# A change to a kernel

A Trainium2 kernel in raw Bass. Each change is traced through the code before it is run; then its result is given, and at the end why.

## The inputs

From the reference program:

~~~python
D_MODEL = 1024
BATCH = 1
SEQ = 1024
DEPTH = 2
DEC_BATCH = 1
DEC_SEQ = 32
PAST_LEN = 1024
CHUNK = 64
N_MEM = 256
NORM_EPS = 1e-6
NEG_INF = -1e30
N_EVEN = (DEPTH + 1) // 2
N_ODD = DEPTH // 2
GLA_HEADS = 4
GLA_DK = 64
GLA_DV = 128
GLA_QK = GLA_HEADS * GLA_DK
GLA_V = GLA_HEADS * GLA_DV
GLA_LR = 16
GLA_TAU = 16.0
SWA_HEADS = 8
SWA_KV_HEADS = 2
SWA_GROUP = SWA_HEADS // SWA_KV_HEADS
SWA_HD = 64
WINDOW = 128
WIN_CHUNKS = WINDOW // CHUNK
N_BUCKETS = 32
MAX_DIST = 128
AB_SIZES = (GLA_QK, GLA_QK, GLA_V, GLA_V, GLA_LR, SWA_HEADS * SWA_HD, SWA_KV_HEADS * SWA_HD, SWA_KV_HEADS * SWA_HD)
AB_SPLIT = tuple(int(s) for s in np.cumsum(AB_SIZES)[:-1])
AB_IN = int(sum(AB_SIZES))
AB_OUT = GLA_V + SWA_HEADS * SWA_HD
RW_HD = 64
RW_HEADS = D_MODEL // RW_HD
RW_DECAY_LORA = 64
RW_A_LORA = 64
RW_G_LORA = 128
RW_LN_EPS = 64e-5
X_HEADS = 4
X_HD = D_MODEL // X_HEADS
D_FF = ((8 * D_MODEL + 3 * 256 - 1) // (3 * 256)) * 256
f32 = jnp.float32
~~~

The reference program's inputs, by name, type and shape:

~~~text
x_prompt: float32 [1, 1024, 1024]
x_sample: float32 [1, 32, 1024]
cache_swa_k: float32 [1, 1, 128, 2, 64]
cache_swa_v: float32 [1, 1, 128, 2, 64]
state_gla: float32 [1, 1, 4, 64, 128]
state_rwkv: float32 [1, 1, 16, 64, 64]
state_shift: float32 [1, 1, 1024]
cache_mem_k: float32 [2, 1, 256, 4, 256]
cache_mem_v: float32 [2, 1, 256, 4, 256]
mem_prompt: float32 [1, 256, 1024]
rel_bias: float32 [32, 8]
norm_mix: float32 [2, 1024]
norm_xattn: float32 [2, 1024]
norm_ffn: float32 [2, 1024]
norm_mem: float32 [2, 1024]
norm_final: float32 [1024]
ab_w_in: float32 [1, 1024, 2320]
gla_w_a2: float32 [1, 16, 256]
gla_b_a: float32 [1, 256]
gla_onorm: float32 [1, 128]
swa_sink: float32 [1, 8]
ab_w_out: float32 [1, 1024, 1024]
rw_mu: float32 [1, 6, 1024]
rw_wr: float32 [1, 1024, 1024]
rw_wk: float32 [1, 1024, 1024]
rw_wv: float32 [1, 1024, 1024]
rw_wo: float32 [1, 1024, 1024]
rw_w0: float32 [1, 1024]
rw_w1: float32 [1, 1024, 64]
rw_w2: float32 [1, 64, 1024]
rw_a0: float32 [1, 1024]
rw_a1: float32 [1, 1024, 64]
rw_a2: float32 [1, 64, 1024]
rw_g1: float32 [1, 1024, 128]
rw_g2: float32 [1, 128, 1024]
rw_kk: float32 [1, 1024]
rw_ka: float32 [1, 1024]
rw_rk: float32 [1, 16, 64]
rw_lnx_w: float32 [1, 1024]
rw_lnx_b: float32 [1, 1024]
xa_wq: float32 [2, 1024, 1024]
xa_wk: float32 [2, 1024, 1024]
xa_wv: float32 [2, 1024, 1024]
xa_wo: float32 [2, 1024, 1024]
ffn_w1: float32 [2, 1024, 2816]
ffn_w3: float32 [2, 1024, 2816]
ffn_w2: float32 [2, 2816, 1024]
~~~

## The kernel

This version passes the check below. Parts that the changes do not touch are left out, as marked.

~~~python
from contextlib import ExitStack, contextmanager
import numpy as np
import concourse.bass as bass
from concourse import mybir
F32 = mybir.dt.float32
F32R = mybir.dt.float32r
ALU = mybir.AluOpType
ACT = mybir.ActivationFunctionType
AX = mybir.AxisListType
ds = bass.ds
P = 128
D = 1024
KT = D // P
SEQ = 1024
DEC = 32
TOK = SEQ + DEC
BLOCKS = 3
BLK = TOK // BLOCKS
C = 32
NCH = TOK // C
NPC = SEQ // C
# ... lines 22 to 25 left out
SWA_HEADS, SWA_KV, WINDOW, CHUNK = 8, 2, 128, 64
N_BUCKETS = 32
KEYS = WINDOW + CHUNK
NEG = -1e30
RH = 16
PAIRS = RH // 2
# ... lines 32 to 36 left out
EXT = WINDOW + SEQ + WINDOW + CHUNK
EXT_CACHE = WINDOW + SEQ
EXT_NEW = EXT_CACHE + WINDOW
SWA_CHUNKS = SEQ // CHUNK + 1
# ... lines 41 to 46 left out
def semaphore(nc, name):
# ... lines 48 to 60 left out
def split(nc, name, src, hi, lo, kt=KT):
    with semaphore(nc, f"{name}_highs") as highs, semaphore(nc, f"{name}_lows") as lows, nc.Block() as block:
# ... lines 63 to 74 left out
def gla_scan(nc, ps, tag, first, n, q, k, v, mask_d, dec, y, state_in, state_out, ident):
    nm, pairs, NH = f"gla{tag}", GLA_HEADS // 2, GLA_HEADS
    with ExitStack() as ctx:
        sb = lambda s, *shape: ctx.enter_context(nc.sbuf_tensor(f"{nm}_{s}", [P, *shape], F32))
        sem = lambda s: ctx.enter_context(semaphore(nc, f"{nm}_{s}"))
# ... lines 80 to 82 left out
        g, kt, vt = sb("g", 2, P), sb("kt", 2, pairs, P), sb("vt", 2, P)
        cleared, mask_in, init_in = sem("cleared"), sem("mask_in"), sem("init_in")
        kv_padded, q_padded, made = sem("kv_padded"), sem("q_padded"), sem("made")
        turned, g_out, kt_out, vt_out = sem("turned"), sem("g_out"), sem("kt_out"), sem("vt_out")
# ... lines 87 to 90 left out
        def _(sp):
            sp.dma_start(mask[:], mask_d).then_inc(mask_in, 16)
            if state_in is not None:
# ... lines 94 to 102 left out
        def _(pool):
# ... lines 104 to 106 left out
            def pad(c, i, s):
                at = ds(c * C + first * C, C)
                def heads(dst, src, done):
                    for h in range(2):
                        cols = dst[:, s].rearrange("r p (a t) -> r (p a) t", t=C)[:, h:h + 7:6, :]
                        nc.gpsimd.tensor_copy(cols, src[:, h, :, at]).then_inc(done, 1)
                pool.wait_ge(made, c + 1)
                heads(kp, k, kv_padded)
                nc.gpsimd.tensor_copy(vst[:, s], v[:, :, at]).then_inc(kv_padded, 1)
# ... lines 116 to 119 left out
        def _(pe):
            pe.sem_inc(used, 2)
            pe.sem_inc(made, 2)
            def make(c, i, s):
# ... lines 124 to 128 left out
                nc.tensor.transpose(ps[:, 2, 0:P], vst[:, s].rearrange("p h t -> p (h t)"), ident[:])\
                    .then_inc(turned, 1)
# ... lines 131 to 136 left out
            def scan(c, i, s):
# ... lines 138 to 141 left out
                for p in range(pairs):
                    mm = nc.tensor.matmul(ps[:, 4, p * P:(p + 1) * P], kt[:, s, p, :], vt[:, s, :], start=True,
# ... lines 144 to 148 left out
                nc.tensor.matmul(ps[:, 5, 0:P], vt[:, s, :], g[:, s, :], start=False, stop=True).then_inc(y_done, 1)
# ... lines 150 to 153 left out
        def _(dve):
            dve.sem_inc(g_out, 1)
            dve.wait_ge(mask_in, 16)
            if state_in is None:
# ... lines 158 to 174 left out
        def _(act):
# ... lines 176 to 178 left out
            def make(c, i, s):
                act.wait_ge(turned, c + 1)
                nc.scalar.activation(kt[:, s], ps[:, 1, 0:pairs * P].rearrange("p (a b) -> p a b", a=pairs),
                                     ACT.Copy).then_inc(kt_out, 1)
                nc.scalar.activation(vt[:, s], ps[:, 2, 0:P], ACT.Copy).then_inc(vt_out, 1)
# ... lines 184 to 188 left out
def delta_scan(nc, ps, a, ra_d, g_d, kbt_d, vt_d, tt_d, dec, y, p_out, s_out, x, x_d, ident):
    N, SLOTS = NPC + 1, 3
    with ExitStack() as ctx:
        sb = lambda s, *shape: ctx.enter_context(nc.sbuf_tensor(f"ds_{s}", [P, *shape], F32))
        sem = lambda s: ctx.enter_context(semaphore(nc, f"ds_{s}"))
        state = sb("state", 2, PAIRS, HD)
        turned = ctx.enter_context(nc.sbuf_tensor("ds_turned", [HD, 2, PAIRS, P], F32))
# ... lines 196 to 218 left out
        bank = lambda b, w=4: ps[:, b, 0:w * HD].rearrange("p (a i) -> p a i", i=HD)
        by_pair = lambda t: t.rearrange("i p (h j) -> i (p h) j", h=2)
        @block.sync
        def _(sp):
            sp.dma_start(of_head[:], a["c_heads"][1]).then_inc(heads_in, 16)
            sp.dma_start(by_pair(turned[:, 0]), a["state_rwkv"][0, 0].rearrange("h i j -> i h j")).then_inc(init_in, 16)
# ... lines 225 to 240 left out
            for n, dst in enumerate((p_out, s_out)):
                sp.dma_start(dst.rearrange("h i j -> i h j"), by_pair(turned[:, n])).then_inc(stored, 16)
# ... lines 243 to 257 left out
        def _(pe):
            pe.wait_ge(init_in, 16)
            for p in range(PAIRS):
                mm = nc.tensor.transpose(ps[:, 7, p * HD:(p + 1) * HD], turned[:, 0, p, :], ident[0:HD, 0:HD])
            mm.then_inc(init_turned, 1)
            side = (slice(0, HD), slice(HD, P))
            def z_part(q, lhs, rhs, start):
                for p in range(4 * q, 4 * q + 4):
                    at = p // 2 % 2 * HD
                    mm = nc.tensor.matmul(ps[side[p % 2], q, at:at + HD], lhs(p).rearrange("r h t -> r (h t)"), rhs(p),
                                          start=start and p < 4 * q + 2, stop=not start, skip_group_check=True)
                return mm
            def y_part(n, lhs, rhs, start):
                for p in range(PAIRS):
                    at = p // 2 * HD
                    mm = nc.tensor.matmul(ps[side[p % 2], 6 + n % 2, at:at + HD], lhs(p),
# ... lines 274 to 276 left out
            for n in range(N):
# ... lines 278 to 297 left out
                for q in range(2):
# ... lines 299 to 301 left out
                    for p in range(4 * q, 4 * q + 4):
                        for h in range(2):
                            r, at = side[p % 2], p // 2 % 2 * HD
                            mm = nc.tensor.matmul(ps[side[h], 2 + 2 * q + p % 2, at:at + HD], tt[r, l % SLOTS, h, sub, p // 2, :],
                                                  z[r, p // 2, :], start=True, stop=True)
                    mm.then_inc(u_done, 1)
                for q in range(2):
                    pe.wait_ge(u_out, 2 * n + q + 1)
                    for p in range(4 * q, 4 * q + 4):
                        for h in range(2):
                            r, at = side[h], p % 4 * HD
                            mm = nc.tensor.matmul(ps[r, 2 + 2 * q, at:at + HD], kbt[r, l % SLOTS, p, sub, :], vu[r, p, :],
# ... lines 314 to 316 left out
            pe.wait_ge(state_ready, 2 * N)
# ... lines 318 to 322 left out
        def _(dve):
# ... lines 324 to 336 left out
            for n in range(N):
# ... lines 338 to 355 left out
            for n in range(2):
                dve.wait_ge(end_turned, n + 1)
                nc.vector.tensor_copy(turned[:, n].rearrange("i (q a) j -> i q (a j)", q=2), ps[0:HD, 2 * n:2 * n + 2, :])\
                    .then_inc(end_out, 1)
        @block.scalar
        def _(act):
# ... lines 362 to 378 left out
            for n in range(N):
                if n + 1 < N:
                    open_out(n + 1)
                empty(n)
def gla_prep(nc, ab, gate, qh, kh, v, dec, keep_d, heads_d):
    with ExitStack() as ctx:
        sb = lambda s: ctx.enter_context(nc.sbuf_tensor(f"gp_{s}", [P, 2, TOK], F32))
        sem = lambda s: ctx.enter_context(semaphore(nc, f"gp_{s}"))
# ... lines 387 to 438 left out
def gla_post(nc, ps, ab, y, gain_d, ones):
    with ExitStack() as ctx:
        sb = lambda s, *shape: ctx.enter_context(nc.sbuf_tensor(f"go_{s}", [P, *shape], F32))
        sem = lambda s: ctx.enter_context(semaphore(nc, f"go_{s}"))
# ... lines 443 to 519 left out
EXT = WINDOW + SEQ + WINDOW + CHUNK
EXT_CACHE = WINDOW + SEQ
EXT_NEW = EXT_CACHE + WINDOW
SWA_CHUNKS = SEQ // CHUNK + 1
def front(nc, ps, a, o, x, h, rs, ident, ones):
    W, MT = 2 * P, NM // P
    with ExitStack() as ctx:
        sb = lambda s, *shape: ctx.enter_context(nc.sbuf_tensor(f"fr_{s}", [P, *shape], F32))
        half = lambda s, *shape: ctx.enter_context(nc.sbuf_tensor(f"fr_{s}", [P, *shape], F32R))
        sem = lambda s: ctx.enter_context(semaphore(nc, f"fr_{s}"))
# ... lines 530 to 536 left out
        turned, copied, highs, lows, products, emptied = (
            sem(s) for s in ("turned", "copied", "highs", "lows", "products", "emptied"))
# ... lines 539 to 545 left out
        N = len(units)
# ... lines 547 to 554 left out
        def _(sp):
            def load_tile(j):
                tok, src, _, _ = tiles[j]
                if j >= 2:
                    sp.wait_ge(turned, 2 * (j - 1))
# ... lines 560 to 576 left out
            for u in range(N):
                if u + 2 < len(tiles):
                    load_tile(u + 2)
                if u + 2 < N:
# ... lines 581 to 583 left out
            store(N - 1)
            for s in range(2):
                sp.wait_ge(stored[s], 16 * N // 2)
# ... lines 587 to 598 left out
        def _(pe):
            def turn(j):
                tok = tiles[j][0]
                pe.wait_ge(tile_in[j % 2], 16 * (j // 2 + 1))
                for hf in range(2):
# ... lines 604 to 609 left out
                    mm.then_inc(turned, 1)
# ... lines 611 to 643 left out
        def _(dve):
            def put(j):
                tok, _, dst, at = tiles[j]
                for hf in range(2):
                    dve.wait_ge(turned, 2 * j + hf + 1)
                    nc.vector.tensor_copy(dst[:, 4 * hf:4 * hf + 4, at:at + tok],
# ... lines 650 to 665 left out
            for u in range(N):
# ... lines 667 to 677 left out
                if u + 2 < N:
                    low(u + 2)
        @block.scalar
        def _(act):
# ... lines 682 to 705 left out
            for u in range(N):
# ... lines 707 to 731 left out
                if u + 2 < N:
                    high(u + 2)
def attend(nc, ps, name, q_d, first, n, tok, mk, mv, out, ident):
    mt = NM // P
    with ExitStack() as ctx:
        sb = lambda s, *shape: ctx.enter_context(nc.sbuf_tensor(f"{name}_{s}", [P, *shape], F32))
        sem = lambda s: ctx.enter_context(semaphore(nc, f"{name}_{s}"))
# ... lines 739 to 741 left out
        mem_in, k_turned, k_copied, used, scored, maxed, negated, exped, inverted, probs = (
            sem(s) for s in ("mem_in", "k_turned", "k_copied", "used", "scored", "maxed", "negated", "exped",
                             "inverted", "probs"))
        p_turned, p_copied, pr_free, o_done, o_out = (
            sem(s) for s in ("p_turned", "p_copied", "pr_free", "o_done", "o_out"))
# ... lines 747 to 762 left out
        def _(pe):
# ... lines 764 to 772 left out
            def scores(c, i, s):
                pe.wait_ge(q_in[s], 16 * i + 16)
                pe.wait_ge(exped, c + 1)
                for h in range(XH):
                    for d in range(2):
                        mm = nc.tensor.matmul(ps[0:tok, 2 * s + h // 2, h % 2 * NM:(h % 2 + 1) * NM],
                                              q[:, s, 2 * h + d, :], kt_[:, 2 * h + d, :],
                                              start=(d == 0), stop=(d == 1))
                mm.then_inc(scored, 1)
                pe.wait_ge(scored, c + 1)
                pe.sem_inc(used, 1)
            def values(c, i, s):
                pe.wait_ge(probs, c + 1)
                pe.wait_ge(p_copied, c + 1)
# ... lines 787 to 789 left out
                mm.then_inc(p_turned, 1)
                pe.wait_ge(p_copied, c + 2)
                pe.sem_inc(pr_free, 1)
                pe.wait_ge(vals_in, 16)
                pe.wait_ge(o_out, c + 1)
# ... lines 795 to 799 left out
                mm.then_inc(o_done, 1)
                pe.wait_ge(o_done, c + 1)
                pe.sem_inc(pt_free, 1)
            staggered(pe, n, scores, values)
        @block.vector
        def _(dve):
# ... lines 806 to 809 left out
            dve.sem_inc(o_out, 1)
            def before(c, i, s):
                dve.wait_ge(scored, c + 1)
                nc.vector.tensor_reduce(mx[0:tok, s], ps[0:tok, 2 * s:2 * s + 2, :]
                                        .rearrange("t b (h k) -> t (b h) k", h=2), AX.X, ALU.max).then_inc(maxed, 1)
                dve.wait_ge(maxed, c + 1)
                nc.vector.tensor_scalar(ng[0:tok, s], mx[0:tok, s], -(XD ** -0.5), None, ALU.mult)\
                    .then_inc(negated, 1)
            def after(c, i, s):
                dve.wait_ge(exped, c + 3)
                nc.vector.reciprocal(rc[0:tok, s], ls[0:tok, s]).then_inc(inverted, 1)
                dve.wait_ge(inverted, c + 1)
                nc.vector.tensor_tensor(pr[0:tok, s], pr[0:tok, s],
                                        rc[0:tok, s].rearrange("r (p o) -> r p o", o=1).broadcast_to([tok, XH, NM]),
                                        ALU.mult).then_inc(probs, 1)
            def put(c):
                dve.wait_ge(o_done, c + 1)
# ... lines 827 to 830 left out
                nc.vector.tensor_tensor(lo, o_, whole(hi), ALU.subtract).then_inc(o_out, 1)
            def step(c, i, s):
                before(c, i, s)
                after(c, i, s)
                put(c - 1)
            before(0, 0, 0)
            after(0, 0, 0)
# ... lines 838 to 842 left out
        def _(act):
            act.sem_inc(exped, 2)
            act.sem_inc(p_copied, 1)
            act.sem_inc(pr_free, 2)
            act.sem_inc(pt_free, 1)
            def exps(c, i, s):
                act.wait_ge(negated, c + 1)
                act.wait_ge(pr_free, c + 1)
                for h in range(XH):
                    op = nc.scalar.activation(pr[0:tok, s, h], ps[0:tok, 2 * s + h // 2, h % 2 * NM:(h % 2 + 1) * NM],
                                              ACT.Exp, bias=ng[0:tok, s, h:h + 1], scale=XD ** -0.5,
                                              accum_out=ls[0:tok, s, h:h + 1])
                op.then_inc(exped, 1)
            def turn(c):
                act.wait_ge(p_turned, c + 1)
                act.wait_ge(pt_free, c + 1)
                nc.scalar.activation(pt[:].rearrange("p (b j) t -> p b j t", b=2),
                                     ps[:, 4:6, 0:4 * tok].rearrange("p b (j t) -> p b j t", j=4), ACT.Copy)\
                    .then_inc(p_copied, 1)
            def step(c, i, s):
                turn(c - 1)
                exps(c, i, s)
            exps(0, 0, 0)
# ... lines 866 to 869 left out
class Weights:
    def __init__(self, nc, ctx, name, units, groups):
# ... lines 872 to 876 left out
        self.highs = ctx.enter_context(semaphore(nc, f"{name}_highs"))
        self.lows = ctx.enter_context(semaphore(nc, f"{name}_lows"))
# ... lines 879 to 905 left out
class Groups:
    def __init__(self, nc, ctx, name, ps, units, width=BLK, ring=2 * BLOCKS):
        self.nc, self.ps, self.width, self.ring = nc, ps, width, ring
        self.done = ctx.enter_context(semaphore(nc, f"{name}_groups"))
        self.emptied = [ctx.enter_context(semaphore(nc, f"{name}_emptied{i}")) for i in range(ring)]
# ... lines 911 to 915 left out
    def sum(self, pe, j, b, rhs, k0=0, k1=None):
        w, kt = self.weights, self.weights.units[j][1]
        k1 = k1 or kt
        at, before = self.place(j, b)
        if b == 0 and k0 == 0:
            pe.wait_ge(w.lows, j + 1)
        if before and k0 == 0:
            pe.wait_ge(self.emptied[at], before)
        bank = self.bank(j, b)
# ... lines 925 to 931 left out
    def wait_emptied(self, eng, j, b):
        at, before = self.place(j, b)
        eng.wait_ge(self.emptied[at], before + 1)
    def frees(self, op, j, b):
        return op.then_inc(self.emptied[self.place(j, b)[0]], 1)
class Rms:
    def __init__(self, nc, ctx, name, x, rs, ones, acc=None, sq=None):
        self.nc, self.x, self.rs, self.ones = nc, x, rs, ones
        sb = lambda s, *shape: ctx.enter_context(nc.sbuf_tensor(f"{name}_{s}", [P, *shape], F32))
        sem = lambda s: ctx.enter_context(semaphore(nc, f"{name}_{s}"))
        self.eps = sb("eps", 1)
        self.sq = sb("sq", 2, BLK) if sq is None else sq
        self.acc = sb("acc", TOK) if acc is None else acc
# ... lines 945 to 975 left out
        self.nc.scalar.activation(rs, bank, ACT.Ln, bias=self.eps[:], scale=1.0 / D).then_inc(self.logs, 1)
# ... lines 977 to 980 left out
class Norm(Rms):
    def __init__(self, nc, ctx, name, x, parts, gain, rs, ones):
# ... lines 983 to 985 left out
        self.gain_in, self.highs, self.lows = (ctx.enter_context(semaphore(nc, f"{name}_{s}"))
# ... lines 987 to 1090 left out
def out_and_feed(nc, ps, name, x, y2, wo, gain, w1, w3, w2, rs, ones, ahead=()):
    nf, part = DFF // P, 8
    parts = [(f0, min(part, nf - f0)) for f0 in range(0, nf, part)]
    with ExitStack() as ctx:
# ... lines 1095 to 1108 left out
        after = Rms(nc, ctx, f"{name}_after", x, rs, ones, norm.acc, norm.sq)
# ... lines 1110 to 1128 left out
        def _(pe):
# ... lines 1130 to 1145 left out
            for b in range(BLOCKS):
                after.total(pe, b, ps[:, 6 + b % 2, 0:BLK])
        @block.scalar
        def _(act):
# ... lines 1150 to 1159 left out
            for p, (f0, n) in enumerate(parts):
# ... lines 1161 to 1176 left out
                for u in range(KT):
                    weights.high(act, first[p] + 2 * n + u + 1)
                    if p == len(parts) - 1:
                        for b in range(BLOCKS):
                            groups.wait_emptied(act, first[p] + 2 * n + u, b)
                            after.square(act, u, b)
            for b in range(BLOCKS):
                after.scale(act, b, ps[:, 6 + b % 2, 0:BLK])
# ... lines 1185 to 1218 left out
        def _(pool):
            norm.set(pool)
            after.set(pool)
# ... lines 1222 to 1229 left out
            for u in range(KT):
                for b in range(BLOCKS):
                    after.add(pool, u, b)
# ... lines 1233 to 1236 left out
def after_mixer(nc, ps, a, o, x, l, split_y, wo, q_d, rs, ident, ones, ahead=()):
# ... lines 1238 to 1256 left out
def low_ranks(nc, ps, a, o, x, rs, x_d, cols, weights, parts, into, mix_d, pairones):
# ... lines 1258 to 1261 left out
    with ExitStack() as ctx:
        sb = lambda s, *shape: ctx.enter_context(nc.sbuf_tensor(f"lr_{s}", [P, *shape], F32))
        sem = lambda s: ctx.enter_context(semaphore(nc, f"lr_{s}"))
# ... lines 1265 to 1269 left out
        SLOTS = 5
# ... lines 1271 to 1283 left out
        count, before = [0] * SLOTS, []
        for n, (dst, u, b) in enumerate(tiles):
            before.append(count[n % SLOTS])
# ... lines 1287 to 1370 left out
        def _(act):
# ... lines 1372 to 1401 left out
            def put(n):
                dst, u, b = tiles[n]
                if n >= SLOTS:
                    act.wait_ge(stored[n % SLOTS], before[n])
# ... lines 1406 to 1444 left out
        def _(dve):
            def norm(b):
                for k in range(KT):
                    spans = [(b * BLK, (b + 1) * BLK, 1)] if b < BLOCKS - 1 else [(b * BLK, SEQ, 1), (SEQ, TOK, 2)]
                    for c0, c1, at in spans:
                        nc.vector.scalar_tensor_tensor(out=h[:, k, at + c0:at + c1], in0=x[:, k, c0:c1],
# ... lines 1451 to 1491 left out
        def _(pool):
# ... lines 1493 to 1495 left out
            for n, (w, there, name, lo, hi) in enumerate(((wa, 2, "w", 0, HD), (wg, 1, "g", 0, P))):
                pool.wait_ge(wa_in if w is wa else wg_in, 16 * there)
                scale(nc.gpsimd, w, 0, name, lo, hi).then_inc(mixed_w, 1)
                pool.wait_ge(mixed_w, n + 1)
                scale(nc.gpsimd, w, 1, name, lo, hi).then_inc(scaled_g if w is wg else scaled, 1)
# ... lines 1501 to 1510 left out
def tables(nc, ps, a, x, rs, groups, parts, w_d, a_d, r_d, mix_d, beta_d, ra_d, g_d, kbt_d, vt_d, lt_d, tt_d, bonus_d, dec, ident,
# ... lines 1512 to 1514 left out
    with ExitStack() as ctx:
        sb = lambda s, *shape: ctx.enter_context(nc.sbuf_tensor(f"tb_{s}", [P, *shape], F32))
        sem = lambda s: ctx.enter_context(semaphore(nc, f"tb_{s}"))
# ... lines 1518 to 1553 left out
        v_turned, vt_out, vt_stored = sem("v_turned"), sem("vt_out"), sem("vt_stored")
# ... lines 1555 to 1573 left out
        def tile_low(eng, ops, n):
            b, k = n // KT % BLOCKS, n % KT
            eng.wait_ge(part_highs, n + 1)
            at = slice(b * BLK, b * BLK + wide(b))
            ops.tensor_tensor(parts[1][:, k, at], ms[:, n % RING, 0:wide(b)], whole(parts[0][:, k, at]), ALU.subtract)\
# ... lines 1579 to 1705 left out
        def _(pe):
# ... lines 1707 to 1741 left out
            def turn(p):
                for b in range(BLOCKS):
                    groups.wait_emptied(pe, 2 * KT + p, b)
                for i in range(3):
# ... lines 1746 to 1755 left out
                    mm.then_inc(v_turned, 1)
# ... lines 1757 to 1785 left out
        def _(act):
# ... lines 1787 to 1807 left out
            def put_k(u, b):
# ... lines 1809 to 1813 left out
                for c0, c1, at in spans(b):
                    op = nc.scalar.activation(K[:, u % 2, c0:c1], bank[:, at:at + c1 - c0], ACT.Copy)
                groups.frees(op, KT + u, b)
            def put_v(u, b):
                if u == 0 and b == 0:
                    act.wait_ge(decayed, PAIRS)
                if u >= 2 and b == 0:
                    act.wait_ge(v_turned, 3 * (u - 1))
# ... lines 1822 to 1824 left out
                for c0, c1, at in spans(b):
                    op = nc.scalar.activation(V[:, u % 2, c0:c1], bank[:, at:at + c1 - c0], ACT.Copy)
# ... lines 1827 to 1865 left out
            def put_vt(p, i):
# ... lines 1867 to 1871 left out
                act.wait_ge(v_turned, 3 * p + i + 1)
# ... lines 1873 to 1875 left out
                if i == 2:
                    at = (c1 - c0) * HD
                    nc.scalar.activation(vts[0:C, c1, :], ps[0:C, 3 + i, at:at + HD], ACT.Copy)
                    nc.scalar.activation(vts[HD:HD + C, c1, :], ps[HD:HD + C, 3 + i, at:at + HD], ACT.Copy)\
# ... lines 1880 to 2064 left out
def delta_post(nc, ps, a, y, bonus_d, g_d, pairones):
    with ExitStack() as ctx:
        sb = lambda s, *shape: ctx.enter_context(nc.sbuf_tensor(f"do_{s}", [P, *shape], F32))
        sem = lambda s: ctx.enter_context(semaphore(nc, f"do_{s}"))
# ... lines 2069 to 2148 left out
def odd_layer(nc, ps, a, o, x, rs, ident, ones, mixed, cols):
# ... lines 2150 to 2153 left out
    vt_d = dram("vt", PAIRS, HD, NCH, HD)
# ... lines 2155 to 2183 left out
def finish(nc, ps, a, o, x, rs, ident):
    pieces = [(i * P, P, o["y_prompt"][0, i * P:(i + 1) * P, :]) for i in range(SEQ // P)]
    pieces.append((SEQ, DEC, o["y_sample"][0]))
    with nc.cleanup_on_exit(), ExitStack() as ctx:
# ... lines 2188 to 2190 left out
        gain_in, normed, turned, copied = (ctx.enter_context(semaphore(nc, f"fin_{s}")) for s in
                                           ("gain_in", "normed", "turned", "copied"))
# ... lines 2193 to 2203 left out
        def _(dve):
            dve.wait_ge(gain_in, 16)
            for i, (c0, tok, dst) in enumerate(pieces):
                if i >= 2:
                    dve.wait_ge(turned, 2 * i - 2)
# ... lines 2209 to 2215 left out
        def _(pe):
            for i, (c0, tok, dst) in enumerate(pieces):
                for q in range(2):
# ... lines 2219 to 2224 left out
                    mm.then_inc(turned, 1)
        @block.scalar
        def _(act):
            for i, (c0, tok, dst) in enumerate(pieces):
                if i >= 4:
                    act.wait_ge(stored[i % 4], 16 * (i // 4))
                for q in range(2):
                    act.wait_ge(turned, 2 * i + q + 1)
# ... lines 2233 to 2237 left out
def even_products(nc, ps, a, o, h, rs, ab, gate, y, ident):
    w = a["ab_w_in"][0]
    wk = w.rearrange("(k p) n -> p k n", p=P)
    table_d = nc.dram_tensor("bias_table", (SWA_HEADS, CHUNK * (KEYS + CHUNK)), F32, kind="Internal").ap()
    GLA0, NG, N = 7, 12, SWA_CHUNKS
    wide_ = KEYS + CHUNK
# ... lines 2244 to 2246 left out
    units = [(lambda dst, r=r: [(dst, wk[:, :, r:r + P])], KT) for r in (ROW_SK, ROW_SK + P)]
    units += [(lambda dst, u=u: load_sq(dst, u), KT) for u in range(4)]
    units.append((lambda dst: [(dst[:, :, 0:GLA_LR], wk[:, :, ROW_LR:ROW_LR + GLA_LR])], KT))
    units += [(lambda dst, u=u: [(dst, wk[:, :, u * P:(u + 1) * P])], KT) for u in range(NG)]
    with ExitStack() as ctx:
        sb = lambda s, *shape: ctx.enter_context(nc.sbuf_tensor(f"sw_{s}", [P, *shape], F32))
        sem = lambda s: ctx.enter_context(semaphore(nc, f"sw_{s}"))
        groups = Groups(nc, ctx, "ab", ps, units, BLK, BLOCKS)
        weights = groups.weights
        ext, q, bias, sink = sb("ext", 2, EXT), sb("q", 4, SEQ + CHUNK), sb("bias", 4, 4, KEYS), sb("sink", 4)
        vt, vt2, sc, pt, pt2 = sb("vt", 2, P), sb("vt2", 2, P), sb("sc", 2, 4, KEYS), sb("pt", 4 * P), sb("pt2", 4 * P)
        mx, ng, lsum, es, rc = (sb(s, 2, 4) for s in ("mx", "ng", "lsum", "es", "rc"))
        cache, stage, bcol = sb("cache", 2, P), sb("st", BLOCKS, BLK), sb("bcol", 2)
        rel = ctx.enter_context(nc.sbuf_tensor("rel", [N_BUCKETS, SWA_HEADS], F32))
        hot = ctx.enter_context(nc.sbuf_tensor("hot", [N_BUCKETS, wide_], F32))
        row = ctx.enter_context(nc.sbuf_tensor("bias_rows", [SWA_HEADS, wide_], F32))
        b = ctx.enter_context(nc.sbuf_tensor("gate_b", [GLA_LR, 2 * P], F32))
        low, new = y[0:GLA_LR, 0, :], y[:, 1, 0:4 * P].rearrange("p (n r) -> p n r", r=P)
        cleared, cache_in, cache_turned, cached, passed = (
            sem(s) for s in ("cleared", "cache_in", "cache_turned", "cached", "passed"))
        new_turned, new_copied, new_out = (sem(s) for s in ("new_turned", "new_copied", "new_out"))
        table_in, looked, row_set, table_out, spread, varied, sink_in, gate_in = (
            sem(s) for s in ("table_in", "looked", "row_set", "table_out", "spread", "varied", "sink_in", "gate_in"))
        gates, gate_out, gate_stored = sem("gates"), sem("gate_out"), sem("gate_stored")
        stored = [sem(f"stored{s}") for s in range(BLOCKS)]
        scored, biased, maxed, negated, exped, summed, inverted, probs = (
            sem(s) for s in ("scored", "biased", "maxed", "negated", "exped", "summed", "inverted", "probs"))
        v_turned, v_copied, p_turned, p_copied, o_done, o_out = (
            sem(s) for s in ("v_turned", "v_copied", "p_turned", "p_copied", "o_done", "o_out"))
        block = ctx.enter_context(nc.Block())
        caches, news = (a["cache_swa_k"], a["cache_swa_v"]), (o["s_swa_k"], o["s_swa_v"])
# ... lines 2278 to 2287 stand in the diff
                    (3, 1, EXT_NEW, DEC, tokens(o["s_swa_v"])[WINDOW - DEC:])]
        @block.sync
        def _(sp):
            for i in range(2):
                sp.dma_start(cache[:, i], tokens(caches[i])).then_inc(cache_in, 16)
            sp.dma_start(rel[:], a["rel_bias"]).then_inc(table_in, 16)
            sp.dma_start(hot[:], a["c_bucket"]).then_inc(table_in, 16)
            heads = a["swa_sink"].rearrange("o (k p) -> k o p", k=SWA_KV)
            for k in range(SWA_KV):
                sp.dma_start(sink[HD * k:HD * k + HD, :], heads[k].broadcast_to([HD, 4])).then_inc(sink_in, 16)
            sp.dma_start(b[:], a["gla_w_a2"][0]).then_inc(gate_in, 16)
            sp.dma_start(bcol[:], a["gla_b_a"][0].rearrange("(t p) -> p t", p=P)).then_inc(gate_in, 16)
            for i in range(2):
                sp.dma_start(tokens(news[i])[0:WINDOW - DEC], tokens(caches[i])[DEC:WINDOW]).then_inc(passed, 16)
            sp.wait_ge(row_set, 1)
            sp.dma_start(table_d.rearrange("h (i x) -> h i x", i=CHUNK),
                         row[:].rearrange("h (o x) -> h o x", o=1).broadcast_to([SWA_HEADS, CHUNK, wide_])).then_inc(table_out, 16)
            sp.wait_ge(table_out, 16)
            skewed = table_d[:, CHUNK - 1:CHUNK - 1 + CHUNK * (wide_ - 1)].rearrange("h (i x) -> i h x", i=CHUNK)
            for k in range(SWA_KV):
                sp.dma_start(bias[HD * k:HD * (k + 1), 0], skewed[:, 4 * k:4 * k + 4, 0:KEYS]).then_inc(spread, 16)
            sp.wait_ge(new_copied, 4)
            for n, _, _, tok, dst in new_rows:
                sp.dma_start(dst, new[0:tok, n]).then_inc(new_out, 16)
            def store_gate(n):
                sp.wait_ge(gate_out, n + 1)
# ... lines 2314 to 2328 left out
        def _(pool):
            nc.gpsimd.memset(ext[:, :, 0:WINDOW], 0.0).then_inc(cleared, 1)
            nc.gpsimd.memset(ext[:, :, EXT_NEW + DEC:EXT], 0.0).then_inc(cleared, 1)
            nc.gpsimd.memset(q[:, :, TOK:SEQ + CHUNK], 0.0).then_inc(cleared, 1)
        @block.tensor
        def _(pe):
            def prelude():
                pe.wait_ge(table_in, 32)
                nc.tensor.matmul(ps[0:SWA_HEADS, 3, 0:wide_], rel[:], hot[:], start=True, stop=True).then_inc(looked, 1)
                pe.wait_ge(cache_in, 32)
                for i in range(2):
                    mm = nc.tensor.transpose(ps[:, 4, i * P:(i + 1) * P], cache[:, i], ident[:])
                mm.then_inc(cache_turned, 1)
            def turn_new():
                for j in range(2):
                    groups.wait_emptied(pe, j, BLOCKS - 1)
                for n, i, c0, tok, _ in new_rows:
                    mm = nc.tensor.transpose(ps[0:tok, 5, n * P:(n + 1) * P], ext[:, i, c0:c0 + tok], ident[:])
                mm.then_inc(new_turned, 1)
            def gate_tile(n):
                u, blk = n // BLOCKS, n % BLOCKS
                pe.wait_ge(gate_in, 32)
                groups.wait_emptied(pe, 6, blk)
                if n >= BLOCKS:
# ... lines 2353 to 2360 stand in the diff
                if c == 0:
                    pe.wait_ge(cached, 1)
                    pe.wait_ge(row_set, 1)
                    pe.wait_ge(cleared, 3)
                    for blk in range(BLOCKS):
# ... lines 2366 to 2385 stand in the diff
                    pe.wait_ge(p_copied, c)
                else:
                    pe.wait_ge(gate_out, 2 * BLOCKS)
                for p in range(4):
                    nc.tensor.transpose(ps[:, 5, p * P:(p + 1) * P], sc[:, c % 2, p, 0:P], ident[:])
                for p in range(4):
                    mm = nc.tensor.transpose(ps[0:CHUNK, 6, p * P:(p + 1) * P], sc[:, c % 2, p, P:KEYS], ident[:])
# ... lines 2393 to 2399 stand in the diff
                both2 = pt2[0:CHUNK, :].rearrange("r (p k q) -> r k p q", p=4, k=2)
                for k, r in enumerate(halves):
                    nc.tensor.matmul(ps[r, 7, 2 * P:4 * P], vt[:, c % 2, r], both[:, k], start=True, stop=False)
                for k, r in enumerate(halves):
                    mm = nc.tensor.matmul(ps[r, 7, 2 * P:4 * P], vt2[0:CHUNK, c % 2, r], both2[:, k], start=False, stop=True)
                mm.then_inc(o_done, 1)
            for j in range(GLA0):
                for blk in range(BLOCKS):
                    groups.sum(pe, j, blk, h)
                if j == 0:
                    prelude()
                if j == 2:
                    turn_new()
# ... lines 2413 to 2427 stand in the diff
            weights.low(dve, 1)
            def keys(j, blk):
                groups.wait_summed(dve, j, blk)
                bank = groups.bank(j, blk)
                new_ = SEQ - blk * BLK
                spans = [(0, BLK, WINDOW + blk * BLK)] if blk < BLOCKS - 1 else [(0, new_, WINDOW + blk * BLK),
                                                                                (new_, BLK, EXT_NEW)]
                for lo, hi, to in spans:
                    op = nc.vector.tensor_tensor(ext[:, j, to:to + hi - lo], bank[:, lo:hi],
                                                 rs[:, blk * BLK + lo:blk * BLK + hi], ALU.mult)
                groups.frees(op, j, blk)
            def bend(dst, j, blk, rows_=slice(0, P)):
                groups.wait_summed(dve, j, blk)
                return groups.frees(nc.vector.tensor_tensor(dst, groups.bank(j, blk)[rows_, :], rs[rows_, columns(blk)], ALU.mult),
                                    j, blk)
            def prelude():
                dve.wait_ge(looked, 1)
                nc.vector.tensor_copy(row[:], ps[0:SWA_HEADS, 3, 0:wide_]).then_inc(row_set, 1)
                dve.wait_ge(cache_turned, 1)
                nc.vector.tensor_copy(ext[:, :, EXT_CACHE:EXT_NEW], ps[:, 4, 0:2 * P].rearrange("p (n t) -> p n t", n=2))\
                    .then_inc(cached, 1)
            def copy_new():
                dve.wait_ge(new_turned, 1)
                for n, _, _, tok, _ in new_rows:
                    nc.vector.tensor_copy(new[0:tok, n], ps[0:tok, 5, n * P:(n + 1) * P]).then_inc(new_copied, 1)
            def vary():
                dve.wait_ge(spread, 16 * SWA_KV)
                for v in range(1, 4):
                    nc.vector.tensor_copy(bias[:, v], bias[:, 0]).then_inc(varied, 1)
                dve.wait_ge(varied, 3)
                for v, lo, hi in ((0, 0, WINDOW), (1, 0, WINDOW - CHUNK), (3, WINDOW + DEC, KEYS)):
                    nc.vector.tensor_scalar(bias[:, v, :, lo:hi], bias[:, v, :, lo:hi], NEG, None, ALU.add).then_inc(varied, 1)
            def before(c):
                s, v = c % 2, 0 if c == 0 else 1 if c == 1 else 3 if c == N - 1 else 2
                dve.wait_ge(scored, c + 1)
                if c == 0:
                    dve.wait_ge(varied, 6)
                    dve.wait_ge(sink_in, 32)
                nc.vector.scalar_tensor_tensor(out=sc[:, s].rearrange("r (b p) k -> r b (p k)", b=2),
                                               in0=ps[:, 3:5, 0:2 * KEYS], scalar=HD ** -0.5,
                                               in1=bias[:, v].rearrange("r (b p) k -> r b (p k)", b=2),
                                               op0=ALU.mult, op1=ALU.add).then_inc(biased, 1)
                dve.wait_ge(biased, c + 1)
                nc.vector.tensor_reduce(mx[:, s], sc[:, s], AX.X, ALU.max).then_inc(maxed, 1)
                dve.wait_ge(maxed, 2 * c + 1)
                nc.vector.tensor_tensor(mx[:, s], mx[:, s], sink[:], ALU.max).then_inc(maxed, 1)
                dve.wait_ge(maxed, 2 * c + 2)
# ... lines 2475 to 2482 stand in the diff
                nc.vector.tensor_tensor(lsum[:, s], lsum[:, s], es[:, s], ALU.add).then_inc(summed, 1)
                dve.wait_ge(summed, c + 1)
                nc.vector.reciprocal(rc[:, s], lsum[:, s]).then_inc(inverted, 1)
                dve.wait_ge(inverted, c + 1)
                nc.vector.tensor_tensor(sc[:, s], sc[:, s],
                                        rc[:, s].rearrange("r (p o) -> r p o", o=1).broadcast_to([P, 4, KEYS]), ALU.mult)\
                    .then_inc(probs, 1)
            def leave(c):
                dve.wait_ge(o_done, c + 1)
                if c == 0:
                    dve.wait_ge(gate_stored, 16 * 2 * BLOCKS)
                    dve.wait_ge(new_out, 64)
                t, width = (c * CHUNK, CHUNK) if c < N - 1 else (SEQ, DEC)
                nc.vector.tensor_copy(y[:, :, t:t + width], ps[:, 7, 2 * P:4 * P]
                                      .rearrange("r (p q) -> r p q", p=4)[:, :, 0:width]).then_inc(o_out, 1)
            for j in range(GLA0):
                if j:
                    weights.low(dve, j + 1)
                for blk in range(BLOCKS):
                    if j < 2:
                        keys(j, blk)
                    elif j < 6:
                        bend(q[:, j - 2, columns(blk)], j, blk)
                    else:
                        bend(low[:, columns(blk)], j, blk, slice(0, GLA_LR))
                if j == 0:
                    prelude()
                if j == 2:
                    copy_new()
                if j == 4:
                    vary()
            for i in range(HALVES):
                j, blk = GLA0 + i // 6, i // 2 % BLOCKS
                if i % 6 == 0:
                    weights.low(dve, j + 1)
                if i % 2:
# ... lines 2519 to 2531 stand in the diff
            weights.load(act, 0)
            weights.load(act, 1)
            weights.high(act, 0)
            weights.high(act, 1)
            def gate_tile(n):
                u, blk = n // BLOCKS, n % BLOCKS
                act.wait_ge(gates, n + 1)
                if n == 0:
                    act.wait_ge(gate_in, 32)
                nc.scalar.activation(y[:, 2 + u, columns(blk)], ps[:, 5 + n % BLOCKS, 0:BLK], ACT.Identity, bias=bcol[:, u:u + 1])\
                    .then_inc(gate_out, 1)
            def exps(c):
                s = c % 2
                act.wait_ge(negated, 2 * c + 2)
                for p in range(4):
                    nc.scalar.activation(sc[:, s, p], sc[:, s, p], ACT.Exp, bias=ng[:, s, p:p + 1], accum_out=lsum[:, s, p:p + 1])
                nc.scalar.activation(es[:, s], es[:, s], ACT.Exp).then_inc(exped, 1)
            def turned(c):
                act.wait_ge(p_turned, c + 1)
                nc.scalar.activation(pt[:], ps[:, 5, :], ACT.Copy)
                nc.scalar.activation(pt2[0:CHUNK, :], ps[0:CHUNK, 6, :], ACT.Copy).then_inc(p_copied, 1)
            for j in range(GLA0):
                if j:
                    weights.high(act, j + 1)
                weights.load(act, j + 2)
            for i in range(HALVES):
                j = GLA0 + i // 6
# ... lines 2559 to 2571 stand in the diff
            h2 = at_right.enter_context(nc.sbuf_tensor("h0", [P, 2, KT, TOK], F32R, side="right"))
            h = (h2[:, 0], h2[:, 1])
            with nc.cleanup_on_exit():
                front(nc, ps, a, o, x, h, rs, ident, ones)
            yb = mix.enter_context(nc.sbuf_tensor("o_b", [P, 4, TOK], F32))
            with nc.cleanup_on_exit():
                even_products(nc, ps, a, o, h, rs, ab, gate, yb, ident)
        ya = mix.enter_context(nc.sbuf_tensor("o_a", [P, 4, TOK], F32))
        dec = mix.enter_context(nc.sbuf_tensor("gla_dec", [P, 2, NCH], F32))
        with nc.cleanup_on_exit():
            with nc.sbuf_tensor("gla_qk", [P, 2, 2, 2, TOK], F32) as qk, nc.sbuf_tensor("gla_v", [P, 4, TOK], F32) as v:
                q, k = qk[:, 0], qk[:, 1]
                gla_prep(nc, ab, gate, q, k, v, dec, a["c_keep"], a["c_heads"])
                gla_scan(nc, ps, "p", 0, NPC, q, k, v, a["c_mask_gla"], dec, ya, None,
                         o["p_gla"][0, 0], ident)
                gla_scan(nc, ps, "s", NPC, 1, q, k, v, a["c_mask_gla"], dec, ya, a["state_gla"][0, 0],
                         o["s_gla"][0, 0], ident)
            gla_post(nc, ps, ab, ya, a["gla_onorm"][0], ones)
        wo = a["ab_w_out"][0]
        def load_out(u, dst):
            col = ds(u * P, P)
            half = wo[GLA_V:D, col].rearrange("(h p d) n -> h d p n", h=2, d=HD)
            return [(dst[:, 0:4, :], wo[0:GLA_V, col].rearrange("(k p) n -> p k n", p=P)),
                    (dst[0:HD, 4:8, :], half[0]), (dst[HD:P, 4:8, :], half[1])]
        def split_y(yh):
# ... lines 2597 to 2607 left out
def build(nc, a, o):
# ... lines 2609 to 2613 left out
    with ExitStack() as top:
        top.enter_context(nc.allow_non_contiguous_dma(reason="gain and bias columns, a few KB each"))
        ps = top.enter_context(nc.psum_tensor("ps", [P, 8, 512], F32))
        x = top.enter_context(nc.sbuf_tensor("x", [P, KT, TOK], F32))
        ident = top.enter_context(nc.sbuf_tensor("ident", [P, P], F32))
        ones = top.enter_context(nc.sbuf_tensor("ones", [P, P], F32))
        rs = top.enter_context(nc.sbuf_tensor("rs", [P, TOK], F32))
# ... lines 2621 to 2625 left out
def shape_constants():
# ... lines 2627 to 2641 left out
    rel = np.arange(KEYS + CHUNK) - (CHUNK - 1) - WINDOW
# ... lines 2643 to 2669 left out
~~~

## The check

Each version is built for the chip and then run in the instruction-level simulator with its race detector on. The run must end, and the outputs must be finite and agree with the reference within bounds. A version can fail by a data race, a semaphore race, a deadlock, NaN or inf, wrong values, a read of memory that it has not written, or a refusal by the build. The simulator fills memory that was never written with NaN and refuses most reads of bytes that still belong to an earlier tile. The race detector takes semaphore waits and drains, with what follows from them, as order. Queue order serves between TensorE's matmuls and transposes, except in the row-tile case below; on another engine it does not order a compute instruction's write after an earlier compute instruction's read, whatever the distance. It also counts as data races, when nothing orders them, two engines on one PSUM bank and 32-partition quadrant, reads included; two matmuls from different row tiles of one tiling mode into one bank and quadrant; and two Pool instructions in which different Q7 cores both read or both write the same 16 partitions, the cores being counted from each operand's start partition. A wait on an engine's compute instruction covers its earlier compute instructions. Most reads of SBUF or PSUM bytes last written under another tensor's name are refused, padding included.

## Change 1, to the kernel above

~~~diff
--- before.py
+++ after.py
@@ -2278,10 +2278,7 @@
         tokens = lambda t: t[0, 0].rearrange("w h d -> w (h d)")
         halves = (slice(0, HD), slice(HD, P))
         at = lambda c: EXT_CACHE if c == N - 1 else c * CHUNK
-        scores_at = lambda i: (i - 1) // 4 if i % 4 == 1 and (i - 1) // 4 < N else None
-        turns_at = lambda i: (i - 6) // 4 if i % 4 == 2 and i >= 6 else None
-        meets_at = lambda i: (i - 7) // 4 if i % 4 == 3 and i >= 7 else None
-        leaves_at = lambda i: (i - 8) // 4 if i % 4 == 0 and i >= 8 else None
+        scores_at = lambda i: (i - 1) // 4 if i % 4 == 1 and (i - 1) // 4 <= N else None
         HALVES = 6 * NG
         new_rows = [(0, 0, SEQ, WINDOW, tokens(o["p_swa_k"])), (1, 1, SEQ, WINDOW, tokens(o["p_swa_v"])),
                     (2, 0, EXT_NEW, DEC, tokens(o["s_swa_k"])[WINDOW - DEC:]),
@@ -2353,8 +2350,6 @@
                     pe.wait_ge(gate_out, n - BLOCKS + 1)
                 elif n == 0:
                     pe.wait_ge(new_copied, 4)
-                elif n == 2:
-                    pe.wait_ge(v_copied, 1)
                 nc.tensor.matmul(ps[:, 5 + n % BLOCKS, 0:BLK], b[:, u * P:(u + 1) * P], low[:, columns(blk)], start=True,
                                  stop=True).then_inc(gates, 1)
             def scores(c):
@@ -2366,20 +2361,16 @@
                         groups.wait_emptied(pe, 5, blk)
                 else:
                     pe.wait_ge(biased, c)
+                    pe.wait_ge(v_copied, c)
                 for p in range(4):
                     for r in halves:
                         mm = nc.tensor.matmul(ps[r, 3 + p // 2, p % 2 * KEYS:(p % 2 + 1) * KEYS],
                                               q[r, p, c * CHUNK:(c + 1) * CHUNK],
                                               ext[r, 0, at(c):at(c) + KEYS], start=True, stop=True)
                 mm.then_inc(scored, 1)
-                if c:
-                    pe.wait_ge(v_copied, c)
-                if c == 1:
-                    pe.wait_ge(gate_out, 2 * BLOCKS)
-                if c >= 2:
-                    pe.wait_ge(o_out, c - 1)
-                nc.tensor.transpose(ps[:, 7, 0:P], ext[:, 1, at(c):at(c) + P], ident[:])
-                nc.tensor.transpose(ps[0:CHUNK, 7, P:2 * P], ext[:, 1, at(c) + P:at(c) + KEYS], ident[:]).then_inc(v_turned, 1)
+                nc.tensor.transpose(ps[:, 3, 2 * KEYS:2 * KEYS + P], ext[:, 1, at(c):at(c) + P], ident[:])
+                nc.tensor.transpose(ps[0:CHUNK, 4, 2 * KEYS:2 * KEYS + P], ext[:, 1, at(c) + P:at(c) + KEYS], ident[:])\
+                    .then_inc(v_turned, 1)
             def turns(c):
                 pe.wait_ge(probs, c + 1)
                 if c:
@@ -2393,7 +2384,7 @@
                 mm.then_inc(p_turned, 1)
             def meets(c):
                 pe.wait_ge(p_copied, c + 1)
-                pe.wait_ge(v_copied, min(c + 2, N))
+                pe.wait_ge(v_copied, c + 1)
                 if c:
                     pe.wait_ge(o_out, c)
                 both = pt[:].rearrange("r (p k q) -> r k p q", p=4, k=2)
@@ -2413,15 +2404,16 @@
             for i in range(HALVES):
                 j, blk, part = GLA0 + i // 6, i // 2 % BLOCKS, i % 2
                 groups.sum(pe, j, blk, h, part * KT // 2, (part + 1) * KT // 2)
-                if scores_at(i) is not None:
-                    scores(scores_at(i))
-                if i in (3, 4):
+                c = scores_at(i)
+                if c:
+                    turns(c - 1)
+                if c is not None and c < N:
+                    scores(c)
+                if c:
+                    meets(c - 1)
+                if i in (2, 3):
                     for n in range(BLOCKS):
-                        gate_tile(BLOCKS * (i - 3) + n)
-                if turns_at(i) is not None:
-                    turns(turns_at(i))
-                if meets_at(i) is not None:
-                    meets(meets_at(i))
+                        gate_tile(BLOCKS * (i - 2) + n)
         @block.vector
         def _(dve):
             weights.low(dve, 0)
@@ -2475,8 +2467,8 @@
                 nc.vector.tensor_scalar(ng[:, s], mx[:, s], -1.0, None, ALU.mult).then_inc(negated, 1)
                 nc.vector.tensor_tensor(es[:, s], sink[:], mx[:, s], ALU.subtract).then_inc(negated, 1)
                 dve.wait_ge(v_turned, c + 1)
-                nc.vector.tensor_copy(vt[:, s], ps[:, 7, 0:P])
-                nc.vector.tensor_copy(vt2[0:CHUNK, s], ps[0:CHUNK, 7, P:2 * P]).then_inc(v_copied, 1)
+                nc.vector.tensor_copy(vt[:, s], ps[:, 3, 2 * KEYS:2 * KEYS + P])
+                nc.vector.tensor_copy(vt2[0:CHUNK, s], ps[0:CHUNK, 4, 2 * KEYS:2 * KEYS + P]).then_inc(v_copied, 1)
             def after(c):
                 s = c % 2
                 dve.wait_ge(exped, c + 1)
@@ -2519,13 +2511,14 @@
                     if j > GLA0:
                         dve.wait_ge(stored[blk], 16 * (j - GLA0))
                     bend(stage[:, blk], j, blk)
-                if scores_at(i) is not None:
-                    before(scores_at(i))
-                if scores_at(i - 2) is not None:
-                    after(scores_at(i - 2))
-                if leaves_at(i) is not None:
-                    leave(leaves_at(i))
-            leave(N - 1)
+                c = scores_at(i)
+                if c is not None and c < N:
+                    before(c)
+                c = scores_at(i - 2)
+                if c:
+                    leave(c - 1)
+                if c is not None and c < N:
+                    after(c)
         @block.scalar
         def _(act):
             nc.scalar.preload_act_table_set(LN_EXP)
@@ -2559,13 +2552,14 @@
                 if i % 6 == 0:
                     weights.high(act, j + 1)
                     weights.load(act, j + 2)
-                if scores_at(i) is not None:
-                    exps(scores_at(i))
-                if i in (3, 4):
+                c = scores_at(i)
+                if c:
+                    turned(c - 1)
+                if c is not None and c < N:
+                    exps(c)
+                if i in (2, 3):
                     for n in range(BLOCKS):
-                        gate_tile(BLOCKS * (i - 3) + n)
-                if turns_at(i) is not None:
-                    turned(turns_at(i))
+                        gate_tile(BLOCKS * (i - 2) + n)
 def even_layer(nc, ps, a, o, x, rs, ident, ones, ab, gate, mixed, cols):
     with ExitStack() as mix:
         with ExitStack() as at_right:
~~~

### Trace

1. The diff, hunk by hunk.
 - Schedule lambdas: `turns_at`, `meets_at` and `leaves_at` go. `scores_at` now also yields N.
 - `gate_tile` on PE: the `n == 2` wait on `v_copied` goes.
 - `scores` on PE: `v_copied >= c` moves ahead of the score matmuls. The waits on `gate_out` and `o_out` go. The V transposes move from bank 7 to columns 384:512 of banks 3 and 4.
 - `meets`: its `v_copied` threshold becomes c + 1.
 - PE loop: order becomes turns(c-1), scores(c), meets(c-1). Gate tiles move to i = 2, 3.
 - DVE `before`: the V copies read banks 3 and 4.
 - DVE loop: before(c) at i, then leave(c-1) and after(c) at i+2. The trailing `leave(N - 1)` goes.
 - ACT loop: turned(c-1), exps(c), gate tiles at i = 2, 3.

2. Schedule ranges. N = 1024/64 + 1 = 17 and HALVES = 72. `scores_at` gives 0 at i=1, 1 at i=5, 16 at i=65 and 17 at i=69. The PE runs turns(16) and meets(16) at i=69. The DVE sees `scores_at(69)` at i=71, so leave(16) runs there. Negative arguments: i=0 gives -2, whose mod 4 is 2, and i=1 gives -1, whose mod 4 is 3; both are None. Every chunk has each stage once.

3. Shapes. KEYS = 192, so 2*KEYS = 384 and 384 + 128 = 512, exactly the end of a 512-word bank. The scores fill columns 0:384 of banks 3 and 4. The transposes fill 384:512, on 128 partitions in bank 3 and 64 in bank 4. No byte overlaps. Outputs and inputs are fp32, and each DVE copy has a single PSUM input, so the operands are legal.

4. Could a transpose clearing `has_written` in banks 3 and 4 spoil a sum? Every score matmul has `start=True, stop=True`, so nothing there is left to accumulate.

5. Could the new order deadlock? First trips:
 - i=1: PE scores(0) needs `cached`, `row_set` and `cleared`, all from earlier code. DVE before(0) follows, and ACT exps(0) needs `negated` 2.
 - i=2: PE gate tiles 0..2 need `new_copied` 4 and `emptied` of unit 6. ACT runs its gate tiles after exps(0), which needs only DVE before(0).
 - i=3: tiles 3..5 need `gate_out` 1..3. DVE after(0) yields `probs` 1.
 - i=5: turns(0) needs `probs` 1 and `gate_out` 6, both available. scores(1) needs `biased` 1 and `v_copied` 1, both from before(0). meets(0) needs `p_copied` 1, which ACT turned(0) gives ahead of exps(1).
 - i=7: DVE leave(0) needs `o_done` 1, `gate_stored` 96 and `new_out` 64. The SP lines doing the gate stores are partly left out; they depend on `gate_out`, which comes earlier than before.
 
 Middle, c=8 at i=33: turns(7) needs `probs` 8 from DVE at i=31 and `p_copied` 7; scores(8) needs `biased` 8 and `v_copied` 8; meets(7) needs `o_out` 7, from leave(6) at i=31. Last, i=69: turns(16) needs `probs` 17 from i=67. No cycle appears in the printed lines.

6. The removed gate waits. Bank 7 no longer carries V, so tile n=2 (bank 7) has no V copy to wait for. meets(0) writes bank 7 after turns(0) waited for `gate_out` 6, which covers ACT's reads of banks 5 to 7. The removed `o_out` wait guarded bank 7 for the V transposes; meets(c) keeps `o_out >= c` for its own write.

7. SBUF slots. before(2) writes `sc[:, 0]` and `vt[:, 0]` after `scored` 3. PE turns(0) and meets(0) are issued before scores(2), and MATMULs complete in order, so both reads are done. turned(c) overwrites `pt` after `p_turned` c+1, which PE signals after meets(c-1). `ng` and `es` of slot s are rewritten two chunks later, after the DVE's own wait on `exped`.

8. Now the shared banks. Can the DVE be reading banks 3 and 4 while the PE writes the V transposes there? PE order in scores(0):
 - 8 score matmuls, the last with `mm.then_inc(scored, 1)`;
 - transpose into `ps[:, 3, 2 * KEYS:2 * KEYS + P]`;
 - transpose into `ps[0:CHUNK, 4, ...]` with `.then_inc(v_turned, 1)`.
 
 `scored` reaches 1 on the final score matmul, before either transpose completes. The DVE's before(0) does `dve.wait_ge(scored, c + 1)`, plus `varied` 6 and `sink_in` 32 for c=0, and then reads `in0=ps[:, 3:5, 0:2 * KEYS]` on all partitions. Its `dve.wait_ge(v_turned, c + 1)` comes only after the reduce, max, negate and subtract.

9. Does anything else order the pair? In the other direction, the PE would need `biased >= c+1` before its transposes. It waits only for `biased >= c` and `v_copied >= c` at the top of scores(c), which concern the previous chunk. For c=1: `biased` 1 and `v_copied` 1 are waited for, yet transpose(1) against the read of scores(1) stays unordered. The `varied` and `sink_in` waits come from DVE and DMA work and do not cover PE transposes. The pair is open for all c from 0 to 16.

10. Does disjointness of columns help? The Trainium skill's PSUM page says a TensorE write and a VectorE read in one bank × 32-partition quadrant collide even at disjoint columns. Bank 3 meets in all four quadrants, bank 4 in quadrants 0 and 1. The check counts this as a data race. With the old bank 7 destination the same overlap in time was harmless.

11. The DVE V copies themselves are ordered: they follow `v_turned`, and the next score matmuls wait for `v_copied`. The first use of banks 3 and 4, in `prelude`, is closed by `row_set` and `cached` in scores(0).

12. Weighing. Schedule, slots, bounds and liveness hold in the printed lines. The one fault is the unordered pair of step 8, present from the first chunk on every schedule, since no semaphore relates the two. The forecast is a PSUM bank conflict reported as a data race, between the V transpose into bank 3 and the DVE's `scalar_tensor_tensor` read of banks 3 and 4.

Verdict before the run: it fails with a data race (chance of passing: 4 in 100).

### Result

The version failed with a data race.

~~~text
PsumBankConflict: PSUM bank conflict (core 0): DVE READ(ps) and the earlier PE WRITE(ps) both use PSUM bank 3, partitions 0-31, and nothing orders them: the earlier instruction is PE instruction #1419 and engine DVE is only synchronized with PE instructions through #1418.
Prior Instruction I-2290 :  PE Matmult out=[dt.float32@ps_set+1920:[[4096, 128], [1, 128]]] in=[dt.float32@ident_set:[[128, 128], [1, 128]], dt.float32@sw_ext_set+1344:[[2688, 128], [1, 128]]] start_tensor_calc=True stop_tensor_calc=True is_transpose=True tile_size=(128, 128) tile_position=(0, 0) 
Current Instruction I-3766 : DVE TensorScalarPtr wait:S[sw_sink_in]>=32 out=[dt.float32@sw_sc_set:[[1536, 128], [1, 768]]] in=[dt.float32@ps_set+1536:[[4096, 128], [512, 2], [1, 384]], 0.125, dt.float32@sw_bias_set:[[3072, 128], [1, 768]]] op0=AluOpType.mult reverse0=False op1=AluOpType.add reverse1=False apply_transpose=False is_tensor_scalar_addr=False is_scalar_tensor_tensor=True is_tensor_tensor_scan=False negate_second_output=False  update:S[sw_biased]++1
~~~

## Trying a fix

Steps 8 to 10 already found this. The earlier write, PE #1419, is the V transpose at ps+1920, column 384 of bank 3; DVE is synchronized only through #1418, the last score matmul, by `scored`. The DVE read, I-3766, starts at ps+1536. `before` must wait for both transposes, hence for `v_turned`, before it reads.

~~~diff
--- before.py
+++ after.py
@@ -2453,4 +2453,5 @@
                 s, v = c % 2, 0 if c == 0 else 1 if c == 1 else 3 if c == N - 1 else 2
                 dve.wait_ge(scored, c + 1)
+                dve.wait_ge(v_turned, c + 1)
                 if c == 0:
                     dve.wait_ge(varied, 6)
~~~

The bank 4 transpose increments `v_turned`, and that wait covers the bank 3 one, so the read starts after both. The PE issues them straight after the scores with no wait between, so no cycle arises. The next writes wait for `biased` and `v_copied`. The later `v_turned` wait becomes redundant. What remains is a hidden second fault, perhaps from leave(0) now at i=7 against the SP gate stores, partly left out; the traced slots make that unlikely. Chance of passing: 90 in 100.

The patched version passed the check.

The run confirms that the added `v_turned` wait in `before(c)` closes the pair and that no further fault shows in the simulator; the patched version was not run on a chip. The patch cures the fault and keeps the change's layout and schedule. It gives up the overlap of the DVE read with the V transposes. By the same rule, letting `scored` count the second transpose instead of the last score matmul would order the pair too. The earlier `scored` wait is now redundant too.

## Why change 1 failed

What must be ordered is a bank and 32-partition quadrant, not a range of columns; the check states this rule, reads included. Before the change V went to bank 7, which the DVE score read does not touch.

A chip is exposed too (not run): by the Trainium skill's page "PSUM — Partial Sum Buffer", such an overlap raises `PSUM_COLLISION`, and colliding reads mostly get wrong data. The actual overlap depends on timing.

The trace in hindsight. The forecast was right, and steps 8 to 10 decided it. The message confirms the bank 3 pair. The bank 4 pair that those steps also raise is likely and is not named by the message; the same wait orders it. Step 5 rested partly on left-out SP gate-store lines. The patched version keeps the schedule of steps 2, 5, 6 and 7, and its pass shows no fault there in the simulator. The trace named no second fault, and none showed.

To carry over. When a matmul or transpose output moves into spare columns of a bank another engine reads, check that every TensorE write to that bank and quadrant is ordered against the read, whichever columns it writes: either the reader waits for the write, or the write waits for the reader.
